# A change to a kernel

A Trainium2 kernel in Tile. Each change is traced through the code before it is run; then its result is given, and at the end why.

## The inputs

From the reference program:

~~~python
D_MODEL = 1024
BATCH = 1
SEQ = 256
DEPTH = 2
DEC_BATCH = 1
DEC_SEQ = 32
PAST_LEN = 512
CHUNK = 64
QBLK = 128
D_MIX = D_MODEL
A_WIDTH = D_MIX // 2
A_HEAD_DIM = 64
A_HEADS = A_WIDTH // (2 * A_HEAD_DIM)
A_VDIM = 2 * A_HEAD_DIM
ATTN_SCALE = A_HEAD_DIM ** -0.5
B_WIDTH = D_MIX // 4
POOL_WINDOWS = (2, 4, 8, 16)
N_POOL_GROUPS = len(POOL_WINDOWS)
POOL_GROUP = B_WIDTH // N_POOL_GROUPS
POOL_HIST = max(POOL_WINDOWS) - 1
C_WIDTH = D_MIX // 4
CONV_W = 3
D_FF = 2816
ROPE_THETA = 10000.0
EPS = 1e-6
NEG_INF = -1e30
D_IN = 3 * A_WIDTH + B_WIDTH + 3 * C_WIDTH
SPLITS = [A_WIDTH, 2 * A_WIDTH, 3 * A_WIDTH, 3 * A_WIDTH + B_WIDTH,
          3 * A_WIDTH + B_WIDTH + C_WIDTH, 3 * A_WIDTH + B_WIDTH + 2 * C_WIDTH]
kernel_name = 'hybrid_stream_diffattn_pool_conv_step'
F32 = jnp.float32
_drawn_inputs = setup_inputs
def setup_inputs(seed: int = 0) -> dict:
    key = jax.random.key(seed)
    ks = jax.random.split(key, 32)
    def nrm(k, shape, s):
        return jax.random.normal(k, shape, F32) * s
    def gain(k, shape):
        return 1.0 + 0.1 * jax.random.normal(k, shape, F32)
    return {
        'x_prompt': nrm(ks[0], (BATCH, SEQ, D_MODEL), 1.0),
        'x_sample': nrm(ks[1], (DEC_BATCH, DEC_SEQ, D_MODEL), 1.0),
        'cache_k': nrm(ks[2], (DEPTH, DEC_BATCH, PAST_LEN, A_HEADS, 2 * A_HEAD_DIM), 1.0),
        'cache_v': nrm(ks[3], (DEPTH, DEC_BATCH, PAST_LEN, A_HEADS, A_VDIM), 1.0),
        'state_pool': nrm(ks[4], (DEPTH, DEC_BATCH, POOL_HIST, B_WIDTH), 1.0),
        'state_conv': nrm(ks[5], (DEPTH, DEC_BATCH, CONV_W - 1, C_WIDTH), 1.0),
        'norm_ffn1': gain(ks[6], (DEPTH, D_MODEL)),
        'ffn1_gate': nrm(ks[7], (DEPTH, D_MODEL, D_FF), D_MODEL ** -0.5),
        'ffn1_up': nrm(ks[8], (DEPTH, D_MODEL, D_FF), D_MODEL ** -0.5),
        'ffn1_down': nrm(ks[9], (DEPTH, D_FF, D_MODEL), D_FF ** -0.5),
        'norm_mix': gain(ks[10], (DEPTH, D_MODEL)),
        'w_in': nrm(ks[11], (DEPTH, D_MODEL, D_IN), D_MODEL ** -0.5),
        'lambda_q1': nrm(ks[12], (DEPTH, A_HEAD_DIM), 0.1),
        'lambda_k1': nrm(ks[13], (DEPTH, A_HEAD_DIM), 0.1),
        'lambda_q2': nrm(ks[14], (DEPTH, A_HEAD_DIM), 0.1),
        'lambda_k2': nrm(ks[15], (DEPTH, A_HEAD_DIM), 0.1),
        'subln': gain(ks[16], (DEPTH, A_VDIM)),
        'pool_w': nrm(ks[17], (DEPTH, N_POOL_GROUPS, POOL_GROUP, POOL_GROUP), POOL_GROUP ** -0.5),
        'pool_scale': gain(ks[18], (DEPTH, B_WIDTH)),
        'conv_w': nrm(ks[19], (DEPTH, CONV_W, C_WIDTH), CONV_W ** -0.5),
        'w_out': nrm(ks[20], (DEPTH, D_MIX, D_MODEL), D_MIX ** -0.5),
        'norm_ffn2': gain(ks[21], (DEPTH, D_MODEL)),
        'ffn2_gate': nrm(ks[22], (DEPTH, D_MODEL, D_FF), D_MODEL ** -0.5),
        'ffn2_up': nrm(ks[23], (DEPTH, D_MODEL, D_FF), D_MODEL ** -0.5),
        'ffn2_down': nrm(ks[24], (DEPTH, D_FF, D_MODEL), D_FF ** -0.5),
        'final_norm': gain(ks[25], (D_MODEL,)),
    }
def setup_inputs(seed=0):
    import zlib
    import numpy as np
    out = dict(_drawn_inputs(seed))
    spreads = {}
    factors = {}
    for name, (base, spread) in spreads.items():
        noise = np.random.default_rng([zlib.crc32(name.encode()), seed]).standard_normal(out[name].shape)
        drawn = base * np.exp(spread * noise) if base else spread * noise
        out[name] = __import__('jax').numpy.asarray(drawn.astype(out[name].dtype))
    for name, factor in factors.items():
        out[name] = (out[name] * factor).astype(out[name].dtype)
    return out
~~~

## The kernel

This version passes the check below. Parts that the changes do not touch are left out, as marked.

~~~python
import math
from contextlib import ExitStack
import numpy as np
import concourse.bass as bass
import concourse.tile as tile
from concourse import mybir
from concourse.masks import make_identity
F32 = mybir.dt.float32
F32R = mybir.dt.float32r
I32 = mybir.dt.int32
AF = mybir.ActivationFunctionType
ALU = mybir.AluOpType
AX = mybir.AxisListType
ET = mybir.EngineType
PSUM = bass.MemoryType.PSUM
P = 128
D = 1024
KD = D // P
SEQ = 256
DEC = 32
T = SEQ + DEC
PAST = 512
DEPTH = 2
DFF = 2816
KF = DFF // P
H = 4
HD = 64
HIST = 15
EPS = 1e-6
NEG = -1e30
CH = 2048
WARM = 10
SPLIT = 4
WINDOWS = (2, 4, 8, 16)
IN_ORDER = [0, 4, 1, 5, 8, 9, 2, 6, 10, 11, 3, 7, 14, 15, 12, 18, 13, 19, 16, 17]
NG = 7 * KD
C_SUB = NG
C_PSC = C_SUB + DEPTH
C_CW = C_PSC + 2 * DEPTH
C_SP = C_CW + 6 * DEPTH
C_SC = C_SP + 2 * DEPTH * HIST
NPAR = C_SC + 2 * DEPTH * 2
K_COS = 0
K_SIN = T
K_COR = 2 * T
K_INVW = K_COR + 32
K_UP = K_INVW + 2
NCON = K_UP + 1
def tile_step(ctx, tc, xT, w_gu, w_dn, w_in, w_out, par, con, lamv, ck, cvp, pw,
              yT, kT_o, vT_o, pool_o, conv_o):
    nc = tc.nc
    V, S, G, PE = nc.vector, nc.scalar, nc.gpsimd, nc.tensor
    const = ctx.enter_context(tc.tile_pool(name="const", bufs=1))
    xp = ctx.enter_context(tc.tile_pool(name="xp", bufs=1))
    raws = ctx.enter_context(tc.tile_pool(name="raws", bufs=3))
    wsp = ctx.enter_context(tc.tile_pool(name="wsp", bufs=5))
    tmp = ctx.enter_context(tc.tile_pool(name="tmp", bufs=2))
    ps_a = ctx.enter_context(tc.tile_pool(name="ps_a", bufs=4, space=PSUM))
    ps_s = ctx.enter_context(tc.tile_pool(name="ps_s", bufs=1, space=PSUM))
    ps_t = ctx.enter_context(tc.tile_pool(name="ps_t", bufs=2, space=PSUM))
# ... lines 61 to 70 left out
    def load_to(n):
        while pos[0] <= min(n, len(chunks) - 1):
            t = raws.tile([P, CH], F32, tag="raw", name="raw")
            i = pos[0]
            if i == 1:
                for a in range(2):
                    nc.sync.dma_start(t[:, a * 1024:(a + 1) * 1024], chunks[i][:, a * 1024:(a + 1) * 1024])
            elif i > 1:
                nc.sync.dma_start(t, chunks[i])
            raw[i] = t
            pos[0] += 1
    def split_to(n, hook=None):
        while pos[1] <= min(n, len(chunks) - 1):
# ... lines 84 to 87 left out
            for a in range(2):
                wh = wsp.tile([P, 8, P], F32R, tag="wh", name="wh")
                wl = wsp.tile([P, 8, P], F32R, tag="wl", name="wl")
                st = 2 if i == 0 else 4 if i == 1 else 8
                for b in range(0, 8, st):
                    if hook is not None:
                        hook((8 * a + b) // st)
                    src, sl = r3[:, 8 * a + b:8 * a + b + st, :], slice(b, b + st)
                    S.activation(wh[:, sl, :], src, AF.Copy)
                    V.tensor_tensor(wl[:, sl, :], src, wh[:, sl, :].bitcast(F32), ALU.subtract)
                pieces.append((wh, wl))
            whl[i] = pieces
            pos[1] += 1
    cur = [0]
    def next_chunk():
        i = cur[0]
        cur[0] += 1
        load_to(i + 3)
        split_to(i + 1)
        return whl.pop(i)
    ones = const.tile([P, P], F32, tag="ones", name="ones")
    V.memset(ones, 1.0)
    act0 = const.tile([P, 1], F32, tag="act0", name="act0")
    S.activation(act0, ones[:, 0:1], AF.Exp)
    par_t = const.tile([P, NPAR], F32, tag="par", name="par")
    nc.gpsimd.dma_start(par_t, par)
    lam_in = const.tile([1, DEPTH * 4, HD], F32, tag="lam_in", name="lam_in")
    nc.gpsimd.dma_start(lam_in, lamv)
    load_to(0)
    xall = xp.tile([P, KD, T], F32, tag="x", name="xall")
    xs = [xall[:, k, :] for k in range(KD)]
    for a, b in ((0, 1), (1, 2), (2, 4), (4, 6), (6, 8)):
# ... lines 120 to 122 left out
    con_t = const.tile([P, NCON], F32, tag="con", name="con")
    nc.sync.dma_start(con_t, con)
    pw_t = const.tile([P, DEPTH * 2, P], F32, tag="pw", name="pw_t")
    nc.sync.dma_start(pw_t, pw)
    def warm_up(n):
        warm = ps_a.tile([P, 512], F32, tag="acc", name="warm")
        for _ in range(n):
            PE.matmul(warm[:, 0:P], ones, ones, start=True, stop=True)
    warm_up(WARM)
    ident = const.tile([P, P], F32, tag="ident", name="ident")
    make_identity(nc, ident)
    mhalf = const.tile([P, 3], F32, tag="mhalf", name="mhalf")
    G.memset(mhalf, -0.5)
    xh = [None] * KD
    xl = [None] * KD
    ssum = [None, None]
    pss = []
    def operands(k, g):
        gc = par_t[:, g * KD + k:g * KD + k + 1]
        xh[k] = xp.tile([P, T], F32R, tag=f"xh{k}", name=f"xh{k}")
        xl[k] = xp.tile([P, T], F32R, tag=f"xl{k}", name=f"xl{k}")
        S.activation(xh[k], xs[k], AF.Copy, scale=gc)
        V.scalar_tensor_tensor(xl[k], xs[k], gc, xh[k].bitcast(F32), ALU.mult, ALU.subtract)
    def square(k, apart=0):
        sq = tmp.tile([P, T], F32, tag=("ssum" if k == 0 else "sq"), name="sq")
        S.activation(sq, xs[k], AF.Square)
        if k == 0 or apart:
            ssum[apart] = sq
        else:
            V.tensor_tensor(ssum[0], ssum[0], sq, ALU.add)
    def square_pool(k):
        sq = tmp.tile([P, T], F32, tag=("ssum" if k == 0 else "sq"), name="sq")
        G.tensor_tensor(sq, xs[k], xs[k], ALU.mult)
        if k == 0:
            ssum[0] = sq
        else:
            G.tensor_tensor(ssum[0], ssum[0], sq, ALU.add)
    TB = ((0, 0, P), (P, 0, P), (T - P, SEQ - T + P, DEC))
    def stats_a():
        ps = ps_t.tile([P, 512], F32, tag="tp", name="ps_ss")
        for b, (t0, _, _) in enumerate(TB):
            PE.matmul(ps[:, b:b + 1], ssum[0][:, t0:t0 + P], ones[:, 0:1], start=True, stop=True)
        a = tmp.tile([P, 3], F32, tag="rs_a", name="rs_a")
        V.tensor_scalar(a, ps[:, 0:3], 1.0 / D, EPS, ALU.mult, ALU.add)
        return diag(a, False)
    def stats_last(part, pss):
        for b, (t0, _, _) in enumerate(TB):
            PE.matmul(pss[b][:, 0:1], ssum[part][:, t0:t0 + P], ones[:, 0:1], start=part == 0, stop=part == 1)
        if part == 0:
            return None
        a = tmp.tile([P, 3], F32, tag="rs_a", name="rs_a")
        for b in range(3):
            V.tensor_scalar(a[:, b:b + 1], pss[b][:, 0:1], 1.0 / D, EPS, ALU.mult, ALU.add)
        return diag(a, True)
    def diag(a, fast):
        r = tmp.tile([P, 3], F32, tag="rs_r", name="rs_r")
        G.tensor_tensor(r, a, mhalf, ALU.pow)
        dg = tmp.tile([P, T], F32, tag="rs_d", name="rs_d", bufs=1)
        for b, (_, o, n) in enumerate(TB):
            if fast and b == 1:
                S.activation(dg[:, b * P:b * P + n], ident[:, o:o + n], AF.Copy, scale=r[:, b:b + 1])
            else:
                V.tensor_scalar(dg[:, b * P:b * P + n], ident[:, o:o + n], r[:, b:b + 1], None, ALU.mult)
        return dg
    def stats_b(dg, sbuf=True):
        ps = ps_t.tile([P, 512], F32, tag="tp", name="ps_r")
        PE.matmul(ps[:, :T], ones, dg, start=True, stop=True)
        if not sbuf:
            return ps[:, :T], None
        R = tmp.tile([P, T], F32, tag="R", name="R")
        V.tensor_copy(R, ps[:, :T])
        return ps[:, :T], R
    def stats_wide():
        ps = ps_t.tile([P, 512], F32, tag="tp", name="ps_w")
        PE.matmul(ps[:, :T], ones, ssum[0], start=True, stop=True)
        a = tmp.tile([P, T], F32, tag="rs_d", name="rs_w", bufs=1)
        V.tensor_scalar(a, ps[:, :T], 1.0 / D, EPS, ALU.mult, ALU.add)
        sh = tmp.tile([P, T], I32, tag="rs_u", name="rs_u", bufs=1)
        V.tensor_scalar(sh, a.bitcast(I32), 1, None, ALU.logical_shift_right)
        y = tmp.tile([P, T], I32, tag="rs_y", name="rs_y", bufs=1)
        V.tensor_scalar(y, sh, -1.0, float(0x5f3759df), ALU.mult, ALU.add)
        w, u = y.bitcast(F32), sh.bitcast(F32)
        for it in range(3):
            V.scalar_tensor_tensor(u, w, 0.25 ** it, w, ALU.mult, ALU.mult)
            V.tensor_tensor(u, u, a, ALU.mult)
            V.scalar_tensor_tensor(w, u, 3.0, w, ALU.subtract, ALU.mult)
        R = tmp.tile([P, T], F32, tag="R", name="R")
        V.tensor_scalar(R, w, -0.125, None, ALU.mult)
        return R
    def mm3(acc, w, b, mh, ml, first, last):
        wh, wl = w[b // 8]
        b = b % 8
        PE.matmul(acc, wh[:, b, :], mh, start=first, stop=False)
        PE.matmul(acc, wl[:, b, :], mh, start=False, stop=False)
        PE.matmul(acc, wh[:, b, :], ml, start=False, stop=last)
    def acc_tile():
        return ps_a.tile([P, 512], F32, tag="acc", name="acc")
    nlam = const.tile([P, DEPTH], F32, tag="nlam", name="nlam")
    gsub = const.tile([P, DEPTH], F32, tag="gsub", name="gsub")
    def small_params():
        lp = const.tile([1, DEPTH * 2, HD], F32, tag="lam_p", name="lam_p")
        la = lam_in.rearrange("o (a b) d -> o a b d", b=2)
        V.tensor_tensor(lp, la[:, :, 0, :], la[:, :, 1, :], ALU.mult)
        ls = const.tile([1, DEPTH, 2], F32, tag="lam_s", name="lam_s")
        V.tensor_reduce(ls.rearrange("o a b -> o (a b)"), lp, AX.X, ALU.add)
        le = const.tile([1, DEPTH, 2], F32, tag="lam_e", name="lam_e")
        S.activation(le, ls, AF.Exp)
        ld = const.tile([1, DEPTH], F32, tag="lam_d", name="lam_d")
        V.tensor_tensor(ld, le[:, :, 1], le[:, :, 0], ALU.subtract)
        for l in range(DEPTH):
            li = 0.8 - 0.6 * math.exp(-0.3 * l)
            V.tensor_scalar(ld[:, l:l + 1], ld[:, l:l + 1], -li, None, ALU.add)
            V.tensor_scalar(gsub[:, l:l + 1], par_t[:, C_SUB + l:C_SUB + l + 1], 1.0 - li, None, ALU.mult)
        return ld
    def bcast_lambda(ld):
        ps = ps_t.tile([P, 512], F32, tag="tp", name="ps_l")
        PE.matmul(ps[:, 0:DEPTH], ones[0:1, :], ld, start=True, stop=True)
        V.tensor_copy(nlam, ps[:, 0:DEPTH])
    def ffn(g_next, first, last):
        with tc.tile_pool(name="hp", bufs=1) as hp:
            R = None
            hh = [hp.tile([P, T], F32R, tag=f"hh{j}", name=f"hh{j}") for j in range(KF)]
            hl = [hp.tile([P, T], F32R, tag=f"hl{j}", name=f"hl{j}") for j in range(KF)]
            def evac(j, a2):
                ag, au = a2
                t1 = tmp.tile([P, T], F32, tag="t1", name="t1")
                V.tensor_tensor(t1, ag[:, :T], R, ALU.mult)
                t2 = tmp.tile([P, T], F32, tag="t2", name="t2")
                V.tensor_tensor(t2, au[:, :T], R, ALU.mult)
                S.activation(t1, t1, AF.Silu)
                h = t2
                V.tensor_tensor(h, t1, t2, ALU.mult)
                S.activation(hh[j], h, AF.Copy)
                V.tensor_tensor(hl[j], h, hh[j].bitcast(F32), ALU.subtract)
# ... lines 257 to 259 left out
            for j in range(KF):
                w = next_chunk()
                if j == 2:
                    sc = ps_s.tile([P, 2, 512], F32, tag="sc", name="sc")
# ... lines 264 to 266 left out
                for k in range(KD):
# ... lines 268 to 273 left out
                    if first and (j, k) == (2, 2):
                        R = stats_b(dg)[1]
                    if not first and (j, k) == (0, 4):
                        R = stats_wide()
# ... lines 278 to 287 left out
            for m in range(KD):
                acc = acc_tile()
                for k in range(KF):
# ... lines 291 to 294 left out
                    if last and b == KD * KF - 8:
                        sc = ps_s.tile([P, 2, 512], F32, tag="sc", name="sc")
                        pss.extend([sc[:, 0, :], sc[:, 1, :], ps_t.tile([P, 512], F32, tag="tp", name="ps_l")])
# ... lines 298 to 304 left out
    def mixer(l, g_next):
        with tc.tile_pool(name="mp", bufs=1) as mp, tc.tile_pool(name="mt", bufs=2) as mt, \
                tc.manual_schedule(engines={ET.Activation, ET.DVE, ET.Pool}):
            kts = mp.tile([P, H, PAST + DEC], F32, tag="kts", name="kts")
            cvt = mp.tile([P, 4, H * P], F32, tag="cvt", name="cvt")
            vtk = mp.tile([P, 2, H * P], F32, tag="vtk", name="vtk")
            vsm = mp.tile([DEC, H * P], F32, tag="vsm", name="vsm")
            vcat = mp.tile([P, H, DEC], F32, tag="vcat", name="vcat")
            qT = [mp.tile([P, T], F32, tag=f"q{h}", name=f"q{h}") for h in range(H)]
            kT = [mp.tile([P, SEQ], F32, tag=f"k{h}", name=f"k{h}") for h in range(H)]
            mh = mp.tile([P, KD, T], F32R, tag="mh", name="mh")
            ml = mp.tile([P, KD, T], F32R, tag="ml", name="ml")
            cosR = mp.tile([P, T], F32, tag="cosR", name="cosR")
            sinR = mp.tile([P, T], F32, tag="sinR", name="sinR")
            es_t = mp.tile([P, 2, PAST + DEC], F32, tag="es", name="es_t")
            sms = mp.tile([P, 4], F32, tag="sms", name="sms")
            hcR = {}
            yc = {}
            R = [None]
# ... lines 324 to 330 left out
            LAG = 0.2
            MARGIN = 1.1
            def charge(eng, cost):
                t = max(busy[eng], stage[0]) + cost
                busy[eng] = t
                stage[1] = max(stage[1], t)
            def start(g):
                t = [clock[0] + LAG, None, g]
                tasks.append(t)
                advance(t, t[0])
                return t
            def advance(t, at):
                stage[0] = stage[1] = at
                need = next(t[2], None)
                if need is None:
                    tasks.remove(t)
                else:
                    t[0], t[1] = stage[1] + LAG + need[0], need
            def ready_at(t):
                _, res, _, dep = t[1]
                at = t[0]
                if dep is not None:
                    at = max(at, done.get(dep, never) + LAG)
                return max(at + MARGIN, min(free[res])) if res else at
            def issue(t, at):
                _, res, cost, _ = t[1]
                if res:
                    slots = free[res]
                    slots[slots.index(min(slots))] = never
                    clock[0] = max(clock[0], at) + cost
                    at = clock[0]
                advance(t, at)
            def release(res):
                slots = free[res]
                slots[slots.index(never)] = stage[1] + LAG
            def mark(key):
                done[key] = stage[1]
            def poll():
                while True:
                    todo = min(((ready_at(t), n) for n, t in enumerate(tasks)), default=(never, 0))
                    if todo[0] > clock[0]:
                        return
                    issue(tasks[todo[1]], todo[0])
            def finish_task(t):
                while t in tasks:
                    at = ready_at(t)
                    others = [(ready_at(o), n) for n, o in enumerate(tasks) if o is not t and not o[1][1]]
                    first = min(others, default=(never, 0))
                    if first[0] < at:
                        issue(tasks[first[1]], first[0])
                    else:
                        issue(t, at)
            def finish_tasks():
                while tasks:
                    at, n = min((ready_at(t), n) for n, t in enumerate(tasks))
                    assert at < never
                    issue(tasks[n], at)
            def finish_until(keys):
                while any(k not in done for k in keys):
                    at, n = min((ready_at(t), n) for n, t in enumerate(tasks))
                    assert at < never
                    issue(tasks[n], at)
                clock[0] = max([clock[0]] + [done[k] for k in keys])
            def wait(res=None, cost=0.0, dep=None):
                return (0.0, res, cost, dep)
            class Costed:
                def __init__(self, eng, name):
                    self.eng, self.name = eng, name
                def __getattr__(self, op):
                    f = getattr(self.eng, op)
                    def call(out, *a, **kw):
                        n = max(a[0].free_size() if a and hasattr(a[0], "free_size") else 0, out.free_size())
                        if self.name == "act":
                            src = a[0]
                            c = (0.05 if src.space == PSUM else 0.1) + n / 1200.0 + (0.1 if "accum_out" in kw else 0.0)
                            c += sum(0.05 for x in ("scale", "bias") if hasattr(kw.get(x), "free_size"))
                        elif self.name == "dve":
                            c = 0.07 + n / 960.0
                        elif op == "tensor_tensor":
                            c = 0.3 + 0.165 * n if n < 4 else 0.1 + n * 0.0023
                        else:
                            c = 0.15
                        charge(self.name, c)
                        return f(out, *a, **kw)
                    return call
            V, S, G = Costed(nc.vector, "dve"), Costed(nc.scalar, "act"), Costed(nc.gpsimd, "pool")
            def main(*a):
                mm3(*a)
                clock[0] += 0.369
                poll()
            splits = {}
            def split_task(i):
                r3 = raw.pop(i).rearrange("p (a b) -> p a b", b=P)
                whl[i] = []
                pos[1] = i + 1
                for a in range(2):
                    wh = wsp.tile([P, 8, P], F32R, tag="wh", name="wh")
                    wl = wsp.tile([P, 8, P], F32R, tag="wl", name="wl")
                    whl[i].append((wh, wl))
                    for b in range(0, 8, SPLIT):
                        src, sl = r3[:, 8 * a + b:8 * a + b + SPLIT, :], slice(b, b + SPLIT)
                        yield wait()
                        S.activation(wh[:, sl, :], src, AF.Copy)
                        yield wait()
                        V.tensor_tensor(wl[:, sl, :], src, wh[:, sl, :].bitcast(F32), ALU.subtract)
            def chunk():
                i = cur[0]
                cur[0] += 1
                load_to(i + 3)
                if i in splits:
                    finish_task(splits.pop(i))
                w = whl.pop(i)
                splits[i + 1] = start(split_task(i + 1))
                return w
            def stats():
                ps = ps_t.tile([P, 512], F32, tag="tp", name="ps_ss")
                for b, (t0, _, _) in enumerate(TB):
                    PE.matmul(ps[:, b:b + 1], ssum[0][:, t0:t0 + P], ones[:, 0:1], start=True, stop=True)
                a = tmp.tile([P, 3], F32, tag="rs_a", name="rs_a")
                V.tensor_scalar(a, ps[:, 0:3], 1.0 / D, EPS, ALU.mult, ALU.add)
                r = tmp.tile([P, 3], F32, tag="rs_r", name="rs_r")
                G.tensor_tensor(r, a, mhalf, ALU.pow)
                yield wait()
                dg = tmp.tile([P, T], F32, tag="rs_d", name="rs_d", bufs=1)
                for b, (_, o, n) in enumerate(TB):
                    V.tensor_scalar(dg[:, b * P:b * P + n], ident[:, o:o + n], r[:, b:b + 1], None, ALU.mult)
                yield wait()
                ps = ps_t.tile([P, 512], F32, tag="tp", name="ps_r")
                PE.matmul(ps[:, :T], ones, dg, start=True, stop=True)
                V.tensor_tensor(sinR, con_t[:, K_SIN:K_SIN + T], ps[:, :T], ALU.mult)
                V.tensor_tensor(cosR, con_t[:, K_COS:K_COS + T], ps[:, :T], ALU.mult)
                yield wait()
                R[0] = tmp.tile([P, T], F32, tag="R", name="R")
                S.activation(R[0], ps[:, :T], AF.Copy)
            def rope(acc, h, isk):
                zw = mt.tile([P, T], F32, tag="zw", name="zw")
                for a in range(4):
                    b = a ^ 1
                    S.activation(zw[32 * a:32 * a + 32, :], acc[32 * b:32 * b + 32, :T], AF.Copy)
                yield wait()
                z = mt.tile([P, T], F32, tag="z", name="z")
                V.tensor_tensor(z, acc[:, :T], cosR, ALU.mult)
                G.tensor_tensor(zw, zw, sinR, ALU.mult)
                yield wait()
                if isk:
                    V.tensor_tensor(kT[h], z[:, :SEQ], zw[:, :SEQ], ALU.add)
                    V.tensor_tensor(kts[:, h, PAST:], z[:, SEQ:], zw[:, SEQ:], ALU.add)
                    nc.sync.dma_start(kT_o[l, h, :, 0:SEQ], kT[h])
                    nc.sync.dma_start(kT_o[l, h, :, SEQ:T], kts[:, h, PAST:])
                    mark(("k", h))
                else:
                    V.tensor_tensor(qT[h], z, zw, ALU.add)
                    mark(("q", h))
            def val(acc, h):
                v = mt.tile([P, SEQ], F32, tag="vT", name="vT")
# ... lines 486 to 490 left out
                tp = ps_t.tile([P, 512], F32, tag="tp", name="tpv")
                for b in range(2):
                    PE.transpose(tp[:, b * P:(b + 1) * P], v[:, b * P:(b + 1) * P], ident)
                yield wait()
                S.activation(vtk[:, :, h * P:(h + 1) * P],
                             tp[:, 0:SEQ].rearrange("p (b e) -> p b e", b=2), AF.Copy)
                release("tp")
                mark(("v", h))
            def val_s():
                yield wait("tp", 0.22)
                tp = ps_t.tile([P, 512], F32, tag="tp", name="tpvs")
                PE.transpose(tp[:, 0:P], vcat.rearrange("p h t -> p (h t)"), ident)
                yield wait()
                for h in range(H):
                    S.activation(vsm[:, h * P:(h + 1) * P], tp[32 * h:32 * h + 32, 0:P], AF.Copy)
                release("tp")
                mark("vs")
            def attn_p(h):
                yield wait(dep=("q", h))
                yield wait("sc", 1.3, ("k", h))
                sc = ps_s.tile([P, 2, 512], F32, tag="sc", name="sc")
                for c in range(2):
                    r = slice(64 * c, 64 * c + 64)
                    PE.matmul(sc[:, c, 0:256], qT[h][r, 128:256], kT[h][r, 0:256], start=True, stop=True)
                    PE.matmul(sc[:, c, 256:384], qT[h][r, 0:128], kT[h][r, 0:128], start=True, stop=True)
                yield wait()
                for c in range(2):
                    V.memset(sc[0:64, c, 64:448].rearrange("p (a b) -> p a b", b=128)[:, 1:3, 0:64], NEG)
                nm = mt.tile([P, 4], F32, tag="nm", name="nm")
                V.tensor_reduce(nm[:, 0:2], sc[:, :, 256:384], AX.X, ALU.max)
# ... lines 521 to 523 left out
                e = mt.tile([P, 2, 384], F32, tag="e", name="e")
                sm = mt.tile([P, 4], F32, tag="sm", name="sm")
# ... lines 526 to 532 left out
                fr = mt.tile([P, 2], F32, tag="fr", name="fr")
# ... lines 534 to 536 left out
                V.scalar_tensor_tensor(a[:, 256:384], e[:, 1, 256:384], fr[:, 0:1], e[:, 0, 256:384],
                                       ALU.mult, ALU.add)
                V.scalar_tensor_tensor(a[:, 0:256], e[:, 1, 0:256], fr[:, 1:2], e[:, 0, 0:256],
                                       ALU.mult, ALU.add)
                yield wait("tp", 0.65)
                tp = ps_t.tile([P, 512], F32, tag="tp", name="tpa")
                for b in range(3):
                    PE.transpose(tp[:, b * P:(b + 1) * P], a[:, b * P:(b + 1) * P], ident)
                yield wait()
                aT = mt.tile([P, 384], F32, tag="aT", name="aT")
                S.activation(aT, tp[:, 0:384], AF.Copy)
                release("tp")
                yield wait(dep=("v", h))
                yield wait("tp", 0.65)
                o = ps_t.tile([P, 512], F32, tag="tp", name="o")
                es = slice(h * P, (h + 1) * P)
                PE.matmul(o[:, 0:P], aT[:, 256:384], vtk[:, 0, es], start=True, stop=True)
                PE.matmul(o[:, P:2 * P], aT[:, 0:128], vtk[:, 0, es], start=True, stop=False)
                PE.matmul(o[:, P:2 * P], aT[:, 128:256], vtk[:, 1, es], start=False, stop=True)
                yield from finish(o, sm[:, 0:2], 2, lambda t: t[:, h, 0:SEQ], ("m", h))
            def finish(o, s1, n, dst, key):
                yield wait()
                on = mt.tile([P, 2, P], F32, tag="on", name="on")
                ssq = mt.tile([P, 2], F32, tag="ssq", name="ssq")
                for b in range(n):
                    S.activation(on[:, b, :], o[:, b * P:(b + 1) * P], AF.Square, accum_out=ssq[:, b:b + 1])
                t = mt.tile([P, 2], F32, tag="nf", name="nf")
                V.scalar_tensor_tensor(t[:, :n], s1, EPS, s1, ALU.mult, ALU.mult)
                yield wait()
                V.scalar_tensor_tensor(t[:, :n], ssq[:, :n], 1.0 / P, t[:, :n], ALU.mult, ALU.add)
                yield wait()
                f = mt.tile([P, 2], F32, tag="nf2", name="nf2")
                G.tensor_tensor(f[:, :n], t[:, :n], mhalf[:, :n], ALU.pow)
                yield wait()
                for b in range(n):
                    S.activation(on[:, b, :], o[:, b * P:(b + 1) * P], AF.Copy, scale=f[:, b:b + 1])
                release("tp")
                yield wait("tp", 0.22 * n)
                tp = ps_t.tile([P, 512], F32, tag="tp", name="tpo")
                for b in range(n):
                    PE.transpose(tp[:, b * P:(b + 1) * P], on[:, b, :], ident)
                yield wait()
                src = tp[:, 0:n * P]
                dh, dl = dst(mh), dst(ml)
                if len(dh.shape) == 3:
                    src = src.rearrange("p (h t) -> p h t", h=H)
                S.activation(dh, src, AF.Copy, scale=gsub[:, l:l + 1])
                yield wait()
                V.scalar_tensor_tensor(dl, src, gsub[:, l:l + 1], dh.bitcast(F32), ALU.mult, ALU.subtract)
                release("tp")
                mark(key)
            def attn_s():
                yield wait(dep=("q", 3))
                yield wait(dep=("k", 3))
                for c in range(2):
                    yield wait("sc", 1.0)
                    sc = ps_s.tile([P, 2, 512], F32, tag="sc", name="scs")
                    r = slice(64 * c, 64 * c + 64)
                    for b in range(2):
                        for h in range(H):
                            PE.matmul(sc[32 * h:32 * h + 32, b, 0:272], qT[h][r, SEQ:T],
                                      kts[r, h, b * 272:(b + 1) * 272], start=True, stop=True)
                    yield wait()
                    nm = mt.tile([P, 1], F32, tag="nms", name="nms")
                    V.tensor_reduce(nm, sc[:, :, 0:272], AX.XY, ALU.max)
                    V.tensor_scalar(nm, nm, -0.125, None, ALU.mult)
                    yield wait()
                    S.activation(es_t[:, c, :].rearrange("p (b k) -> p b k", b=2), sc[:, :, 0:272], AF.Exp,
                                 scale=0.125, bias=nm, accum_out=sms[:, c:c + 1])
                    release("sc")
                yield wait()
                fr = mt.tile([P, 1], F32, tag="frs", name="frs")
                V.reciprocal(fr, sms[:, 1:2])
                V.scalar_tensor_tensor(fr, fr, nlam[:, l:l + 1], sms[:, 0:1], ALU.mult, ALU.mult)
                a = es_t[:, 0, :]
                V.scalar_tensor_tensor(a, es_t[:, 1, :], fr, es_t[:, 0, :], ALU.mult, ALU.add)
                aT = mp.tile([P, 5, P], F32, tag="aTs", name="aTs")
                yield wait("tp", 0.87)
                tp = ps_t.tile([P, 512], F32, tag="tp", name="tps")
                for b in range(4):
                    PE.transpose(tp[:, b * P:(b + 1) * P], a[:, b * P:(b + 1) * P], ident)
                yield wait("tp", 0.22)
                tp2 = ps_t.tile([P, 512], F32, tag="tp", name="tps2")
                PE.transpose(tp2[:DEC, 0:P], a[:, PAST:], ident)
                S.activation(aT[:, 0:4, :], tp.rearrange("p (b q) -> p b q", b=4), AF.Copy)
                S.activation(aT[:DEC, 4, :], tp2[:DEC, 0:P], AF.Copy)
                release("tp")
                release("tp")
                yield wait(dep="vs")
                yield wait("tp", 1.5)
                o = ps_t.tile([P, 512], F32, tag="tp", name="os")
                for b in range(5):
                    for h in range(H):
                        kk = slice(0, P) if b < 4 else slice(0, DEC)
                        vv = cvt[:, b, h * P:(h + 1) * P] if b < 4 else vsm[:, h * P:(h + 1) * P]
                        PE.matmul(o[32 * h:32 * h + 32, 0:P], aT[kk, b, 32 * h:32 * h + 32], vv,
                                  start=b == 0, stop=b == 4)
                yield from finish(o, sms[:, 0:1], 1, lambda t: t[:, 0:H, SEQ:T], "ms")
            def pool(acc, g):
                L = HIST + SEQ + HIST + DEC
                e = mt.tile([P, L], F32, tag="ext", name="ext")
# ... lines 638 to 645 left out
                w = mt.tile([P, L], F32, tag="ws", name="ws")
                w2 = mt.tile([P, L], F32, tag="ws2", name="ws2")
                G.tensor_tensor(w[:, 1:], e[:, 1:], e[:, :L - 1], ALU.add)
                if g == 0:
                    yield wait()
                    lag = 2
                else:
                    G.tensor_tensor(w2[:, 3:], w[:, 3:], w[:, 1:L - 2], ALU.add)
                    G.tensor_tensor(w[:, 7:], w2[:, 7:], w2[:, 3:L - 4], ALU.add)
                    yield wait()
                    lag = 8
                V.scalar_tensor_tensor(w2[:, HIST:], w[:, HIST - lag:L - lag], con_t[:, K_UP:K_UP + 1],
                                       w[:, HIST:], ALU.mult, ALU.add)
                V.tensor_tensor(w2[:, HIST:HIST + 16], w2[:, HIST:HIST + 16],
                                con_t[:, K_COR + 16 * g:K_COR + 16 * g + 16], ALU.mult)
                d = mt.tile([P, T], F32, tag="pd", name="pd")
                iw = con_t[:, K_INVW + g:K_INVW + g + 1]
                V.scalar_tensor_tensor(d[:, :SEQ], w2[:, HIST:HIST + SEQ], iw, e[:, HIST:HIST + SEQ],
                                       ALU.mult, ALU.subtract)
# ... lines 665 to 667 left out
                yp = ps_t.tile([P, 512], F32, tag="tp", name="yp")
# ... lines 669 to 677 left out
            def times_R(acc, tag):
                t = mt.tile([P, T], F32, tag=tag, name=tag, bufs=1)
                V.tensor_tensor(t, acc[:, :T], R[0], ALU.mult)
                return t
            def conv(acc, g):
                L = 2 + SEQ + 2 + DEC
                e = mt.tile([P, L], F32, tag="ext", name="cext")
# ... lines 685 to 693 left out
                y = mt.tile([P, L], F32, tag="ws", name="cy")
                cw = [par_t[:, C_CW + l * 6 + j * 2 + g:C_CW + l * 6 + j * 2 + g + 1] for j in range(3)]
                S.activation(y[:, 2:], e[:, 0:L - 2], AF.Copy, scale=cw[0])
                yield wait()
                V.scalar_tensor_tensor(y[:, 2:], e[:, 1:L - 1], cw[1], y[:, 2:], ALU.mult, ALU.add)
                V.scalar_tensor_tensor(y[:, 2:], e[:, 2:], cw[2], y[:, 2:], ALU.mult, ALU.add)
                yc[g] = y
                mark(("y", g))
            def gate(acc, g):
                b = times_R(acc, f"bgR{g}")
                yield wait(dep=("y", g))
                y = yc[g]
                m = mt.tile([P, T], F32, tag="pd", name="cm")
                V.tensor_tensor(m[:, :SEQ], b[:, :SEQ], y[:, 2:2 + SEQ], ALU.mult)
                V.tensor_tensor(m[:, SEQ:], b[:, SEQ:], y[:, 4 + SEQ:], ALU.mult)
                yield wait()
                S.activation(mh[:, 6 + g, :], m, AF.Copy)
                yield wait()
                V.tensor_tensor(ml[:, 6 + g, :], m, mh[:, 6 + g, :].bitcast(F32), ALU.subtract)
                mark(("m", 6 + g))
            def after(mi, acc):
# ... lines 715 to 732 left out
            def residual(m, acc):
                V.tensor_tensor(xs[m], acc[:, :T], xs[m], ALU.add)
                yield wait()
                gc = par_t[:, g_next * KD + m:g_next * KD + m + 1]
                xh[m] = xp.tile([P, T], F32R, tag=f"xh{m}", name=f"xh{m}")
                xl[m] = xp.tile([P, T], F32R, tag=f"xl{m}", name=f"xl{m}")
                S.activation(xh[m], xs[m], AF.Copy, scale=gc)
                sq = tmp.tile([P, T], F32, tag=("ssum" if m == 0 else "sq"), name="sq")
                S.activation(sq, xs[m], AF.Square)
                yield wait()
                V.scalar_tensor_tensor(xl[m], xs[m], gc, xh[m].bitcast(F32), ALU.mult, ALU.subtract)
                if m == 0:
                    ssum[0] = sq
                else:
                    V.tensor_tensor(ssum[0], ssum[0], sq, ALU.add)
            nc.scalar.activation(act0, xl[0][:, 0:1].bitcast(F32), AF.Exp, scale=0.0)
            busy["act"] = 1.3
            w = chunk()
            a2 = [acc_tile() for _ in range(2)]
            for q in range(2):
                for k in range(KD - 1):
                    main(a2[q][:, :T], w, q * KD + k, xh[k], xl[k], k == 0, False)
                    if q == 1 and k == 2:
                        st = start(stats())
            for q in range(2):
                k = KD - 1
                main(a2[q][:, :T], w, q * KD + k, xh[k], xl[k], False, True)
            finish_task(st)
            for q in range(2):
                after(IN_ORDER[q], a2[q])
            for i in range(2, 20, 2):
                w = chunk()
                if i == 4:
                    nc.sync.dma_start(kts[:, :, 0:PAST], ck[l])
                if i == 8:
                    nc.sync.dma_start(cvt, cvp[l])
                for q in range(2):
                    acc = acc_tile()
                    for k in range(KD):
                        main(acc[:, :T], w, q * KD + k, xh[k], xl[k], k == 0, k == KD - 1)
                    after(IN_ORDER[i + q], acc)
            order = [4, 5, 0, 1, 2, 3, 6, 7]
            acc4 = [acc_tile() for _ in range(4)]
            for n in range(4):
# ... lines 777 to 780 left out
                for q in range(4):
                    for a, k in enumerate(ks):
                        main(acc4[q][:, :T], w, (n % 2) * 8 + 2 * q + a, mh[:, k, :], ml[:, k, :],
                             k == order[0], k == order[-1])
                    if n == 3:
                        start(residual(q, acc4[q]))
            S.activation(act0, mh[:, 7, 0:1].bitcast(F32), AF.Silu, scale=0.0)
            for m in range(4, KD):
                if m % 2 == 0:
# ... lines 790 to 794 left out
            finish_tasks()
    yg = None
    ld = small_params()
    split_to(0, lambda k: operands(k, 0))
    for k in range(KD):
        square_pool(k)
    for l in range(DEPTH):
        ffn(3 * l + 1, l == 0, False)
        mixer(l, 3 * l + 2)
        if l + 1 == DEPTH:
            yp = ctx.enter_context(tc.tile_pool(name="yp", bufs=1))
            yg = yp.tile([P, KD, T], F32, tag="yg", name="yg")
        ffn(3 * l + 3, False, l + 1 == DEPTH)
    warm_up(4)
    dg = stats_last(1, pss)
    warm_up(6)
    R = stats_b(dg, False)[0]
# ... lines 812 to 815 left out
_OUTS = [
# ... lines 817 to 846 left out
    def gu(g, u):
        w = np.stack([g, u], axis=1).reshape(DEPTH, 2, KD, P, KF, P)
        return w.transpose(0, 4, 3, 2, 1, 5).reshape(DEPTH, KF, P, CH)
    def dn(w):
        w = w.reshape(DEPTH, KF, P, KD, P).transpose(0, 2, 3, 1, 4)
        return w.reshape(DEPTH, P, KF // 2, CH).transpose(0, 2, 1, 3)
# ... lines 853 to 883 left out
def kernel(**inputs):
# ... lines 885 to 888 left out
    for name, a in _pack(inputs).items():
        a = np.ascontiguousarray(a)
        arrays[f"in_{name}"] = a
        args.append(nc.dram_tensor(f"in_{name}", a.shape, mybir.dt.from_np(a.dtype), kind="ExternalInput").ap())
    for n, (shape, dt) in enumerate(_OUTS):
        args.append(nc.dram_tensor(f"out_{n}", shape, dt, kind="ExternalOutput").ap())
# ... lines 895 to 907 left out
~~~

## The check

Each version is built for the chip and then run in the instruction-level simulator with its race detector on. The run must end, and the outputs must be finite and agree with the reference within bounds. A version can fail by a data race, a semaphore race, a deadlock, NaN or inf, wrong values, a read of memory that it has not written, or a refusal by the build. The simulator fills memory that was never written with NaN and refuses most reads of bytes that still belong to an earlier tile. Tile gives a tile its slot at its first write; tiles of one tag take their slots in the order in which the code first writes them, while other ready work may be reordered; a deadlock over slots is found when the kernel is built. The race detector takes semaphore waits and drains, with what follows from them, as order. Queue order serves between TensorE's matmuls and transposes, except in the row-tile case below; on another engine it does not order a compute instruction's write after an earlier compute instruction's read, whatever the distance. It also counts as data races, when nothing orders them, two engines on one PSUM bank and 32-partition quadrant, reads included; two matmuls from different row tiles of one tiling mode into one bank and quadrant; and two Pool instructions in which different Q7 cores both read or both write the same 16 partitions, the cores being counted from each operand's start partition. A wait on an engine's compute instruction covers its earlier compute instructions. Most reads of SBUF or PSUM bytes last written under another tensor's name are refused, padding included.

## Change 1, to the kernel above

~~~diff
--- before.py
+++ after.py
@@ -107,6 +107,7 @@
         return whl.pop(i)
     ones = const.tile([P, P], F32, tag="ones", name="ones")
     V.memset(ones, 1.0)
+    ones_r = const.tile([P, P], F32R, tag="ones_r", name="ones_r")
     act0 = const.tile([P, 1], F32, tag="act0", name="act0")
     S.activation(act0, ones[:, 0:1], AF.Exp)
     par_t = const.tile([P, NPAR], F32, tag="par", name="par")
@@ -131,8 +132,11 @@
     warm_up(WARM)
     ident = const.tile([P, P], F32, tag="ident", name="ident")
     make_identity(nc, ident)
+    V.tensor_copy(ones_r, ones)
     mhalf = const.tile([P, 3], F32, tag="mhalf", name="mhalf")
     G.memset(mhalf, -0.5)
+    eps_t = const.tile([P, 1], F32, tag="eps", name="eps")
+    G.memset(eps_t, EPS)
     xh = [None] * KD
     xl = [None] * KD
     ssum = [None, None]
@@ -192,9 +196,20 @@
         R = tmp.tile([P, T], F32, tag="R", name="R")
         V.tensor_copy(R, ps[:, :T])
         return ps[:, :T], R
+    def spread_split(S, V):
+        sh = tmp.tile([P, T], F32R, tag="rs_u", name="rs_h", bufs=1)
+        sl = tmp.tile([P, T], F32R, tag="rs_y", name="rs_l", bufs=1)
+        S.activation(sh, ssum[0], AF.Copy)
+        V.tensor_tensor(sl, ssum[0], sh.bitcast(F32), ALU.subtract)
+        return [sh, sl]
+    def spread_sum(parts):
+        ps = ps_t.tile([P, 512], F32, tag="tp", name="ps_w")
+        for n in range(2):
+            PE.matmul(ps[:, :T], ones_r, parts[n], start=n == 0, stop=n == 1)
+        parts.clear()
+        return ps
     def stats_wide():
-        ps = ps_t.tile([P, 512], F32, tag="tp", name="ps_w")
-        PE.matmul(ps[:, :T], ones, ssum[0], start=True, stop=True)
+        ps = spread_sum(spread_split(S, V))
         a = tmp.tile([P, T], F32, tag="rs_d", name="rs_w", bufs=1)
         V.tensor_scalar(a, ps[:, :T], 1.0 / D, EPS, ALU.mult, ALU.add)
         sh = tmp.tile([P, T], I32, tag="rs_u", name="rs_u", bufs=1)
@@ -443,25 +458,25 @@
                 splits[i + 1] = start(split_task(i + 1))
                 return w
             def stats():
-                ps = ps_t.tile([P, 512], F32, tag="tp", name="ps_ss")
-                for b, (t0, _, _) in enumerate(TB):
-                    PE.matmul(ps[:, b:b + 1], ssum[0][:, t0:t0 + P], ones[:, 0:1], start=True, stop=True)
-                a = tmp.tile([P, 3], F32, tag="rs_a", name="rs_a")
-                V.tensor_scalar(a, ps[:, 0:3], 1.0 / D, EPS, ALU.mult, ALU.add)
-                r = tmp.tile([P, 3], F32, tag="rs_r", name="rs_r")
-                G.tensor_tensor(r, a, mhalf, ALU.pow)
-                yield wait()
-                dg = tmp.tile([P, T], F32, tag="rs_d", name="rs_d", bufs=1)
-                for b, (_, o, n) in enumerate(TB):
-                    V.tensor_scalar(dg[:, b * P:b * P + n], ident[:, o:o + n], r[:, b:b + 1], None, ALU.mult)
-                yield wait()
-                ps = ps_t.tile([P, 512], F32, tag="tp", name="ps_r")
-                PE.matmul(ps[:, :T], ones, dg, start=True, stop=True)
-                V.tensor_tensor(sinR, con_t[:, K_SIN:K_SIN + T], ps[:, :T], ALU.mult)
-                V.tensor_tensor(cosR, con_t[:, K_COS:K_COS + T], ps[:, :T], ALU.mult)
-                yield wait()
-                R[0] = tmp.tile([P, T], F32, tag="R", name="R")
-                S.activation(R[0], ps[:, :T], AF.Copy)
+                parts = spread_split(S, V)
+                yield wait()
+                ps = spread_sum(parts)
+                r = tmp.tile([P, T], F32, tag="R", name="R")
+                a = tmp.tile([P, T], F32, tag="rs_d", name="rs_w", bufs=1)
+                u = tmp.tile([P, T], F32, tag="rs_y", name="rs_t", bufs=1)
+                S.activation(r, ps[:, :T], AF.Sqrt, scale=1.0 / D, bias=eps_t)
+                nc.scalar.activation(act0, r[:, 0:1], AF.Exp, scale=0.0)
+                charge("act", 1.4)
+                V.tensor_scalar(a, ps[:, :T], 1.0 / D, EPS, ALU.mult, ALU.add)
+                yield wait()
+                V.reciprocal(r, r)
+                V.tensor_tensor(u, r, r, ALU.mult)
+                V.scalar_tensor_tensor(u, u, -0.5, a, ALU.mult, ALU.mult)
+                V.scalar_tensor_tensor(r, u, 1.5, r, ALU.add, ALU.mult)
+                R[0] = r
+                yield wait()
+                V.tensor_tensor(sinR, con_t[:, K_SIN:K_SIN + T], r, ALU.mult)
+                V.tensor_tensor(cosR, con_t[:, K_COS:K_COS + T], r, ALU.mult)
             def rope(acc, h, isk):
                 zw = mt.tile([P, T], F32, tag="zw", name="zw")
                 for a in range(4):
@@ -588,23 +603,35 @@
             def attn_s():
                 yield wait(dep=("q", 3))
                 yield wait(dep=("k", 3))
+                yield wait("sc")
+                yield wait("tp", 1.3)
+                tn = ps_t.tile([P, 512], F32, tag="tp", name="scn")
+                sc = ps_s.tile([P, 2, 512], F32, tag="sc", name="scs")
+                for dst, k0, n in ((tn[:, 0:2 * DEC].rearrange("p (c k) -> p c k", c=2), PAST, DEC), (sc, 0, PAST)):
+                    for h in range(H):
+                        for c in range(2):
+                            r = slice(64 * c, 64 * c + 64)
+                            PE.matmul(dst[32 * h:32 * h + 32, c, 0:n], qT[h][r, SEQ:T], kts[r, h, k0:k0 + n],
+                                      start=True, stop=True)
+                yield wait()
+                sn = mt.tile([P, 2, DEC], F32, tag="sn", name="sn", bufs=1)
+                S.activation(sn, tn[:, 0:2 * DEC].rearrange("p (c k) -> p c k", c=2), AF.Copy)
+                release("tp")
+                nm = mt.tile([P, 4], F32, tag="nms", name="nms")
+                V.tensor_reduce(nm[:, 0:2], sc, AX.X, ALU.max)
+                V.tensor_reduce(nm[:, 2:4], sn, AX.X, ALU.max)
+                V.tensor_tensor(nm[:, 0:2], nm[:, 0:2], nm[:, 2:4], ALU.max)
+                V.tensor_scalar(nm[:, 0:2], nm[:, 0:2], -0.125, None, ALU.mult)
+                yield wait()
                 for c in range(2):
-                    yield wait("sc", 1.0)
-                    sc = ps_s.tile([P, 2, 512], F32, tag="sc", name="scs")
-                    r = slice(64 * c, 64 * c + 64)
-                    for b in range(2):
-                        for h in range(H):
-                            PE.matmul(sc[32 * h:32 * h + 32, b, 0:272], qT[h][r, SEQ:T],
-                                      kts[r, h, b * 272:(b + 1) * 272], start=True, stop=True)
-                    yield wait()
-                    nm = mt.tile([P, 1], F32, tag="nms", name="nms")
-                    V.tensor_reduce(nm, sc[:, :, 0:272], AX.XY, ALU.max)
-                    V.tensor_scalar(nm, nm, -0.125, None, ALU.mult)
-                    yield wait()
-                    S.activation(es_t[:, c, :].rearrange("p (b k) -> p b k", b=2), sc[:, :, 0:272], AF.Exp,
-                                 scale=0.125, bias=nm, accum_out=sms[:, c:c + 1])
-                    release("sc")
-                yield wait()
+                    S.activation(es_t[:, c, 0:PAST], sc[:, c, :], AF.Exp, scale=0.125, bias=nm[:, c:c + 1],
+                                 accum_out=sms[:, c:c + 1])
+                release("sc")
+                for c in range(2):
+                    S.activation(es_t[:, c, PAST:], sn[:, c, :], AF.Exp, scale=0.125, bias=nm[:, c:c + 1],
+                                 accum_out=sms[:, 2 + c:3 + c])
+                yield wait()
+                V.tensor_tensor(sms[:, 0:2], sms[:, 0:2], sms[:, 2:4], ALU.add)
                 fr = mt.tile([P, 1], F32, tag="frs", name="frs")
                 V.reciprocal(fr, sms[:, 1:2])
                 V.scalar_tensor_tensor(fr, fr, nlam[:, l:l + 1], sms[:, 0:1], ALU.mult, ALU.mult)
@@ -745,7 +772,7 @@
                     ssum[0] = sq
                 else:
                     V.tensor_tensor(ssum[0], ssum[0], sq, ALU.add)
-            nc.scalar.activation(act0, xl[0][:, 0:1].bitcast(F32), AF.Exp, scale=0.0)
+            nc.scalar.activation(act0, xl[0][:, 0:1].bitcast(F32), AF.Sqrt, scale=0.0)
             busy["act"] = 1.3
             w = chunk()
             a2 = [acc_tile() for _ in range(2)]
~~~

### Trace

1. The hunks in order.
- New `ones_r` [128,128] F32R in `const`.
- `V.tensor_copy(ones_r, ones)`; new `eps_t` [128,1], set by `G.memset`.
- `spread_split`: F32R tiles under tags `rs_u`, `rs_y` (bufs=1); `spread_sum`: one `tp` bank, two accumulating matmuls; `stats_wide` uses them.
- `stats`: one `tp` tile instead of two; tags `R`, `rs_d`, `rs_y`; Sqrt on ACT, Newton step on DVE.
- `attn_s`: new `tn` (tag `tp`, one bank), one `sc` tile (two banks) for both c, new `sn`, `nm` [128,4], `sms[:, 2:4]`.
- The table-priming activation on `act0` changes from Exp to Sqrt with scale 0.

The deciding bodies of `after`, `ffn` and parts of `attn_p`, `val`, `pool` are left out.

2. First writes. `ones_r` is written by `V.tensor_copy(ones_r, ones)` before any `spread_sum` is traced, so Tile places the wait for the matmul. The output is F32R in SBUF, and 1.0 is exact. `eps_t` is written by `G.memset(eps_t, EPS)`, in SBUF, before its use as `bias`. `sn` is fully written by the Copy, `nm[:, 2:4]` by the second reduce, `sms[:, 2:4]` by the accum_out for c = 0, 1 (columns 2 and 3). No new name is read before its write.

3. Slots in `stats_wide`. Can the single slots of `rs_u` and `rs_y` lock up? `rs_h` is written by ACT, read by DVE (`sl`) and by matmul n=0. `rs_l` is read by matmul n=1. The next `rs_u` tile is first written by the shift, whose input `a` comes from `ps`, so it follows both matmuls. The next `rs_y` tile is written after that. The releases depend on nothing later in the chain; no cycle.

4. `spread_sum` accumulation: `start=n == 0, stop=n == 1` on `ps[:, :T]`, 288 fp32 columns, 1152 bytes, inside one 2 KiB bank. Both matmuls use K = 128, the full array, so one row tile and queue order holds. The sum of the high and low parts gives the column sums of `ssum[0]` on all 128 partitions.

5. `stats` values. r = sqrt(ss/1024 + eps), a = ss/1024 + eps. After `reciprocal`, r ≈ a^-0.5; u = r², then u = -0.5·r²·a, then r = (u + 1.5)·r. That is one Newton step for the inverse root. The Trainium skill, page "ScalarE: Activation LUTs", warns of a loose sqrt budget; the step squares that relative error. `sinR`, `cosR` take the same factor as before. ACT and DVE both read `ps`; the bank tracking of Tile serialises two different engines on one bank. `u` (tag `rs_y`) is first written after `reciprocal`, which follows the matmul that read `rs_l`. The WAR on `r` between the ACT Exp read of `r[:, 0:1]` and the DVE in-place reciprocal is cross-engine and gets a wait. `act0` Sqrt of 0·x is sqrt(0) = 0, finite.

6. `stats` timing in the trace. `finish_task(st)` runs the generator to its end before `after(IN_ORDER[q], a2[q])`, so `R[0]`, `sinR`, `cosR` are traced before their readers. `stats` takes a `tp` tile outside the `free` bookkeeping, at a point where only the weight split task runs; two slots exist.

7. The new score matmuls, first destination. `tn[:, 0:64]` is viewed as [p, c, 32], so c = 0 is columns 0:32 (bytes 0–127) and c = 1 is columns 32:64 (bytes 128–255) of the same bank. Loop by hand:
- h=0, c=0: `r = slice(0, 64)`, operands at SBUF partitions 0–63, row tile 0; output partitions 0–31, columns 0:32.
- h=0, c=1: `r = slice(64, 128)`, operands at partitions 64–127, row tile 64; output partitions 0–31, columns 32:64.
- h=2, c=0/1: row tiles 0 and 64, output quadrant 2, same bank.
- h=3, c=0/1: row tiles 0 and 64, quadrant 3, same bank.

Every pair has K = 64, M = 32, hence one tiling mode, two row tiles, one bank and one quadrant.

8. Does anything order the pair? The two matmuls are adjacent on the PE queue. They write disjoint columns, so no WAW on bytes exists. No drain, no `yield`, and no other engine's instruction lies between them. Inputs `qT[h]` and `kts[:, h, PAST:]` were written earlier and give waits only on DVE producers, not on the previous matmul. The Trainium skill, page "PSUM — Partial Sum Buffer", states that different row tiles may not access the same bank at the same time, that software must synchronise them, and that the collision was measured at four or more columns per matmul; here each writes 32. The check's own terms exclude queue order across row tiles and count this pair as a data race. Tile gives two TensorE instructions queue order only. The removed code had `for c in range(2)` outermost with a fresh `sc` tile per c, whose single slot was released only after the Exp read it; that slot wait separated row tile 0 from row tile 64, and it leaves with the removed block. The pair in `tn` is unordered on every schedule.

9. Second destination. `sc[32*h:32*h+32, c, 0:512]`: c = 0 goes to bank 0 of the tile, c = 1 to bank 1, 512 fp32 each, exactly one bank. Each bank is written by one row tile only, in four different quadrants. No collision there, and `sc` and `tn` are separate live tiles with separate banks.

10. `start=True` on c = 1 in `tn` clears the written-bits of the bank in that quadrant, not the data. Each matmul is its own group with `stop=True`, and nothing accumulates later, so the c = 0 scores would stay readable. Values are not the issue.

11. The rest of `attn_s`. `nm[:, 0:2]` is the max over 512 past and 32 new keys per c; the Exps fill `es_t[:, c, 0:512]` and `[512:544]`; sums are added into `sms[:, 0:2]`. Key order matches the later transposes (four blocks of 128, then `a[:, PAST:]`). Bookkeeping: `wait("sc")` then `wait("tp")` holds `sc` while waiting for `tp`; holders of `tp` in `finish` and `val` release without needing `sc`, and `attn_p` takes `tp` only after its score stage. Each wait has one matching release. PSUM total is unchanged: 4 + 2 + 2 banks.

12. Build and space. Added SBUF: 512 B for `ones_r`, a padded `eps_t`, 256 B for `sn`; `rs_u`, `rs_y`, `rs_d` keep 1152 B. Growth is small. PSUM writes by matmul are fp32; GpSimd touches no PSUM.

13. Weighing. The statistics path closes at steps 3 to 6. The fault of step 8 is certain on every schedule and is met in layer 0 at the first pair h=0, c=0/1 into `tn`. A build refusal over unseen lines is only possible. The forecast is a data race of the PSUM bank-conflict kind.

Verdict before the run: it fails with a data race (chance of passing: 4 in 100).

### Result

The version failed with a data race.

~~~text
PsumBankConflict: PSUM bank conflict (core 0): PE WRITE(scn_3321) and the earlier PE WRITE(scn_3321) both use PSUM bank 6, partitions 0-31, and nothing orders them: the earlier instruction is PE instruction #2011 and engine PE is only synchronized with PE instructions through #1956. PSUM collision: two Tensor Engine matmuls from different row tiles (stationary operands at SBUF partitions 0 and 64, tiling mode 64x32) write the same PSUM bank quadrant (partitions 0-31 and 0-31) without ordering. The PE array runs different row tiles of one tiling mode concurrently; on trn2 this is NRT error 1004 (PSUM_COLLISION) at 4 or more fp32 columns per matmul and silently wrong sums at 1-2 columns.
Prior Instruction I-3323 :  PE Matmult out=[dt.float32@scn_3321_set:[[512, 32], [1, 32]]] in=[dt.float32@kts_2505_set+512:[[2176, 64], [1, 32]], dt.float32@q0_2510_set+256:[[288, 64], [1, 32]]] start_tensor_calc=True stop_tensor_calc=True tile_size=(64, 32) tile_position=(0, 0) 
Current Instruction I-3324 :  PE Matmult out=[dt.float32@scn_3321_set+32:[[512, 32], [1, 32]]] in=[dt.float32@kts_2505_set+139776:[[2176, 64], [1, 32]], dt.float32@q0_2510_set+18688:[[288, 64], [1, 32]]] start_tensor_calc=True stop_tensor_calc=True tile_size=(64, 32) tile_position=(64, 0) 
~~~

## Trying a fix

Steps 7 and 8 found this fault: I-3323 and I-3324 are h=0, c=0 and c=1, row tiles 0 and 64, both writing `scn_3321` in bank 6, partitions 0-31, columns 0:32 and 32:64. Each half `c` needs its own bank; `sc` is full, so a second `tp` tile supplies it.

~~~diff
--- before.py
+++ after.py
@@ -605,17 +605,19 @@
                 yield wait(dep=("k", 3))
                 yield wait("sc")
-                yield wait("tp", 1.3)
-                tn = ps_t.tile([P, 512], F32, tag="tp", name="scn")
+                yield wait("tp", 0.65)
+                yield wait("tp", 0.65)
+                tn = [ps_t.tile([P, 512], F32, tag="tp", name=f"scn{c}") for c in range(2)]
                 sc = ps_s.tile([P, 2, 512], F32, tag="sc", name="scs")
-                for dst, k0, n in ((tn[:, 0:2 * DEC].rearrange("p (c k) -> p c k", c=2), PAST, DEC), (sc, 0, PAST)):
+                for dst, k0, n in ((tn, PAST, DEC), ([sc[:, 0, :], sc[:, 1, :]], 0, PAST)):
                     for h in range(H):
                         for c in range(2):
                             r = slice(64 * c, 64 * c + 64)
-                            PE.matmul(dst[32 * h:32 * h + 32, c, 0:n], qT[h][r, SEQ:T], kts[r, h, k0:k0 + n],
+                            PE.matmul(dst[c][32 * h:32 * h + 32, 0:n], qT[h][r, SEQ:T], kts[r, h, k0:k0 + n],
                                       start=True, stop=True)
                 yield wait()
                 sn = mt.tile([P, 2, DEC], F32, tag="sn", name="sn", bufs=1)
-                S.activation(sn, tn[:, 0:2 * DEC].rearrange("p (c k) -> p c k", c=2), AF.Copy)
-                release("tp")
+                for c in range(2):
+                    S.activation(sn[:, c, :], tn[c][:, 0:DEC], AF.Copy)
+                    release("tp")
                 nm = mt.tile([P, 4], F32, tag="nms", name="nms")
                 V.tensor_reduce(nm[:, 0:2], sc, AX.X, ALU.max)
~~~

Each of the four banks now takes matmuls from one row tile only, in four quadrants, and any reuse of a bank follows the reads that release it. The new risk is slots: this task holds `sc` and both `tp` slots. Other printed holders release `tp` without asking for a second or for `sc`, and `tps` with `tps2` already takes two. PSUM stays at eight banks. A later fault that the first one hid remains possible, but none is visible. Chance of passing: 87 in 100.

The patched version passed the check.

The run confirms that the collision in `attn_s` is gone and that both `tp` slots can be held there without a deadlock in this build; the patched version was not run on a chip. The patch cures the fault and keeps the single score pass. Its price is slots: no other task can hold a `tp` slot until the copies into `sn`. The slot argument also rests on left-out lines: where `val` and `pool` wait for `tp`, and where `attn_p` releases `sc`. The pass tests the release order only for this build's schedule.

## Why change 1 failed

The Trainium skill, page "PSUM — Partial Sum Buffer", gives the rule: different row tiles must not access one bank at the same time, and software has to keep them apart.

In the passing kernel each `c` took a fresh `sc` tile from the one-slot pool `ps_s`, so the second half waited for the Exp of the first. A run on a chip would be hit too: that page reports an error at four or more columns, and each matmul here writes more (not run on a chip).

The trace in hindsight. Steps 7 and 8 decided it, and they hold: they ran the first pair by hand and noted that the `sc` slot wait left with the removed block.

Step 11 rested on left-out lines where `attn_p` releases `sc` and where `val` takes its `tp` slot. Step 6 relied on the left-out end of `ffn` leaving `tp` free. Step 13's doubt about a build refusal is settled, since the run reached the simulator. The patched version, which passed the check, keeps the statistics path and the `sc` layout of step 9.

To carry over. When a change moves a loop over operand partition halves inside, or packs the outputs into one PSUM tile, list row tile, bank and quadrant for each pair of matmuls with no wait between them, neighbouring or not. Two row tiles of one tiling mode in one bank and quadrant need separate banks, separate quadrants, a real wait or an explicit drain, even at disjoint columns.
